# A change to a kernel

A Trainium2 kernel in Tile for eight cores. Each change is traced through the code before it is run; then its result is given, and at the end why.

## The reference

~~~python
import math
import jax, jax.numpy as jnp
from jax import lax
import numpy as np
D_MODEL = 1024
BATCH = 1
SEQ = 256
DEPTH = 2
CHUNK = 64
N_A = DEPTH // 2
N_B = DEPTH - N_A
D_FF = 2816
GMLP_WIDTH = 4 * D_MODEL
GMLP_HALF = GMLP_WIDTH // 2
GMLP_WINDOW = 128
GMLP_GROUPS = 8
GMLP_GROUP_DIM = GMLP_HALF // GMLP_GROUPS
N_HEADS = 16
HEAD_DIM = D_MODEL // N_HEADS
LEFT_CHUNKS = 8
BAND = (LEFT_CHUNKS + 1) * CHUNK
LEFT_PAD = LEFT_CHUNKS * CHUNK
MAX_REL = 4 * CHUNK
N_REL = (CHUNK - 1) + MAX_REL + 1
ALPHA = (2.0 * DEPTH) ** 0.25
BETA = (8.0 * DEPTH) ** -0.25
LN_EPS = 1e-5
N_MOD = 9
kernel_name = "hybrid_gmlp_yoco_chunk_attention_encoder"
def layer_norm(x, g, b):
    xf = x.astype(jnp.float32)
    mu = jnp.mean(xf, axis=-1, keepdims=True)
    var = jnp.mean(jnp.square(xf - mu), axis=-1, keepdims=True)
    return ((xf - mu) * lax.rsqrt(var + LN_EPS)).astype(x.dtype) * g + b
def swiglu(h, w_gu, w_down):
    gu = h @ w_gu
    g, u = jnp.split(gu, 2, axis=-1)
    return (jax.nn.silu(g) * u) @ w_down
def gmlp_mixer(h, w_in, b_in, ln_g, ln_b, w_s, b_s, w_out):
    B, S, _ = h.shape
    z = jax.nn.gelu(h @ w_in + b_in, approximate=False)
    u, v = jnp.split(z, 2, axis=-1)
    v = layer_norm(v, ln_g, ln_b)
    v = v.reshape(B, S // GMLP_WINDOW, GMLP_WINDOW, GMLP_GROUPS, GMLP_GROUP_DIM)
    t = np.arange(GMLP_WINDOW)
    mask = ((t[None, :] // CHUNK) <= (t[:, None] // CHUNK)).astype(np.float32)
    ws = w_s * jnp.asarray(mask, dtype=w_s.dtype)[None]
    s = jnp.einsum('gts,bnsgc->bntgc', ws, v) + b_s.T[None, None, :, :, None]
    return (u * s.reshape(B, S, GMLP_HALF)) @ w_out
def chunk_band_attention(h, w_q, rel_bias, w_o, k_pad, v_pad):
    B, S, _ = h.shape
    n_chunks = S // CHUNK
    q = (h @ w_q).reshape(B, n_chunks, CHUNK, N_HEADS, HEAD_DIM)
    q = jnp.transpose(q, (1, 0, 2, 3, 4))
    t = np.arange(CHUNK)
    r = np.arange(BAND)
    dist = t[:, None] + LEFT_PAD - r[None, :]
    idx = np.clip(dist, -(CHUNK - 1), MAX_REL) + (CHUNK - 1)
    bias = rel_bias[:, idx].astype(jnp.float32)
    scale = HEAD_DIM ** -0.5
    r_j = jnp.arange(BAND, dtype=jnp.int32)
    def one_chunk(args):
        n, qn = args
        start = n * CHUNK
        kn = lax.dynamic_slice_in_dim(k_pad, start, BAND, axis=1)
        vn = lax.dynamic_slice_in_dim(v_pad, start, BAND, axis=1)
        valid = (start - LEFT_PAD + r_j) >= 0
        sc = jnp.einsum('bthd,brhd->bhtr', qn, kn).astype(jnp.float32) * scale + bias
        sc = jnp.where(valid[None, None, None, :], sc, -jnp.inf)
        p = jax.nn.softmax(sc, axis=-1).astype(vn.dtype)
        return jnp.einsum('bhtr,brhd->bthd', p, vn)
    out = lax.map(one_chunk, (jnp.arange(n_chunks, dtype=jnp.int32), q))
    out = jnp.transpose(out, (1, 0, 2, 3, 4)).reshape(B, S, D_MODEL)
    return out @ w_o
def setup_float32(seed: int = 0) -> dict:
    key = jax.random.key(0)
    ks = jax.random.split(key, 24)
    D = D_MODEL
    f32 = jnp.float32
    nrm = lambda k, shape: jax.random.normal(k, shape, dtype=f32)
    v_scale = jnp.concatenate([jnp.ones((D,), f32), jnp.full((D,), BETA, f32)])
    return {
        "x": nrm(ks[0], (BATCH, SEQ, D)),
        "c": nrm(ks[1], (BATCH, D)),
        "w_ada": nrm(ks[2], (DEPTH, D, N_MOD * D)) * (0.1 * D ** -0.5),
        "b_ada": nrm(ks[3], (DEPTH, N_MOD * D)) * 0.01,
        "ln_g": 1.0 + 0.01 * nrm(ks[4], (DEPTH, 3, D)),
        "ln_b": 0.01 * nrm(ks[5], (DEPTH, 3, D)),
        "ffn_gu": nrm(ks[6], (DEPTH, 2, D, 2 * D_FF)) * D ** -0.5,
        "ffn_down": nrm(ks[7], (DEPTH, 2, D_FF, D)) * (BETA * D_FF ** -0.5),
        "gmlp_w_in": nrm(ks[8], (N_A, D, GMLP_WIDTH)) * D ** -0.5,
        "gmlp_b_in": 0.01 * nrm(ks[9], (N_A, GMLP_WIDTH)),
        "gmlp_ln_g": 1.0 + 0.01 * nrm(ks[10], (N_A, GMLP_HALF)),
        "gmlp_ln_b": 0.01 * nrm(ks[11], (N_A, GMLP_HALF)),
        "gmlp_w_s": nrm(ks[12], (N_A, GMLP_GROUPS, GMLP_WINDOW, GMLP_WINDOW)) * (0.5 * GMLP_WINDOW ** -0.5),
        "gmlp_b_s": 1.0 + 0.01 * nrm(ks[13], (N_A, GMLP_GROUPS, GMLP_WINDOW)),
        "gmlp_w_out": nrm(ks[14], (N_A, GMLP_HALF, D)) * (BETA * GMLP_HALF ** -0.5),
        "w_ada_kv": nrm(ks[15], (D, 2 * D)) * (0.1 * D ** -0.5),
        "b_ada_kv": 0.01 * nrm(ks[16], (2 * D,)),
        "w_kv": nrm(ks[17], (D, 2 * D)) * D ** -0.5 * v_scale[None, :],
        "attn_w_q": nrm(ks[18], (N_B, D, D)) * D ** -0.5,
        "attn_rel_bias": 0.5 * nrm(ks[19], (N_B, N_HEADS, N_REL)),
        "attn_w_o": nrm(ks[20], (N_B, D, D)) * (BETA * D ** -0.5),
    }
def reference_float32(x, c, w_ada, b_ada, ln_g, ln_b, ffn_gu, ffn_down,
              gmlp_w_in, gmlp_b_in, gmlp_ln_g, gmlp_ln_b, gmlp_w_s, gmlp_b_s, gmlp_w_out,
              w_ada_kv, b_ada_kv, w_kv, attn_w_q, attn_rel_bias, attn_w_o):
    B, S, D = x.shape
    c_act = jax.nn.silu(c)
    k_pad = None
    v_pad = None
    for l in range(DEPTH):
        mod = (c_act @ w_ada[l] + b_ada[l]).reshape(B, 1, N_MOD, D)
        shift = [mod[:, :, 3 * i] for i in range(3)]
        scl = [mod[:, :, 3 * i + 1] for i in range(3)]
        gate = [1.0 + mod[:, :, 3 * i + 2] for i in range(3)]
        h = x * (1.0 + scl[0]) + shift[0]
        y = swiglu(h, ffn_gu[l, 0], ffn_down[l, 0])
        x = layer_norm(ALPHA * x + 0.5 * gate[0] * y, ln_g[l, 0], ln_b[l, 0])
        h = x * (1.0 + scl[1]) + shift[1]
        if l < N_A:
            y = gmlp_mixer(h, gmlp_w_in[l], gmlp_b_in[l], gmlp_ln_g[l], gmlp_ln_b[l],
                           gmlp_w_s[l], gmlp_b_s[l], gmlp_w_out[l])
        else:
            j = l - N_A
            y = chunk_band_attention(h, attn_w_q[j], attn_rel_bias[j], attn_w_o[j], k_pad, v_pad)
        x = layer_norm(ALPHA * x + gate[1] * y, ln_g[l, 1], ln_b[l, 1])
        h = x * (1.0 + scl[2]) + shift[2]
        y = swiglu(h, ffn_gu[l, 1], ffn_down[l, 1])
        x = layer_norm(ALPHA * x + 0.5 * gate[2] * y, ln_g[l, 2], ln_b[l, 2])
        if l == N_A - 1:
            mkv = (c_act @ w_ada_kv + b_ada_kv).reshape(B, 1, 2, D)
            hkv = x * (1.0 + mkv[:, :, 1]) + mkv[:, :, 0]
            kv = hkv @ w_kv
            k = kv[..., :D].reshape(B, S, N_HEADS, HEAD_DIM)
            v = kv[..., D:].reshape(B, S, N_HEADS, HEAD_DIM)
            pad = ((0, 0), (LEFT_PAD, 0), (0, 0), (0, 0))
            k_pad = jnp.pad(k, pad)
            v_pad = jnp.pad(v, pad)
    return x
_drawn_inputs = setup_float32
def setup_float32(seed=0):
    import zlib
    import numpy as np
    out = dict(_drawn_inputs(seed))
    spreads = {}
    factors = {'b_ada': 8.0,
     'gmlp_b_in': 8.0,
     'gmlp_ln_g': 64.0,
     'gmlp_ln_b': 64.0,
     'gmlp_b_s': 54.774,
     'w_ada_kv': 5.077,
     'b_ada_kv': 27.216,
     'attn_rel_bias': 4.599}
    for name, (base, spread) in spreads.items():
        noise = np.random.default_rng([zlib.crc32(name.encode()), seed]).standard_normal(out[name].shape)
        drawn = base * np.exp(spread * noise) if base else spread * noise
        out[name] = __import__('jax').numpy.asarray(drawn.astype(out[name].dtype))
    for name, factor in factors.items():
        out[name] = (out[name] * factor).astype(out[name].dtype)
    return out
def setup_inputs():
    return {k: jnp.asarray(v).astype(jnp.bfloat16) for k, v in setup_float32(0).items()}
def reference(**inputs):
    out = reference_float32(**{k: v.astype(jnp.float32) for k, v in inputs.items()})
    return jax.tree.map(lambda v: v.astype(jnp.bfloat16), out)
~~~

## The kernel

This version passes the check below.

~~~python
import concourse.bass as bass
from concourse import mybir
F32 = mybir.dt.float32
BF16 = mybir.dt.bfloat16
ALU = mybir.AluOpType
ACT = mybir.ActivationFunctionType
AX = mybir.AxisListType
C8 = ("core_a", "core_b", "hbm")
ALPHA = (2.0 * 2) ** 0.25
EPS = 1e-5
CS = (0, 128, 224)
FF = 352
ORDER = """
mod0 A:rstd,mm0,mm1,rbc,e0,e1,mm2 vec mA A:f0,f1,e2 sx0 A:f2 w4 vec2 own0 w2 rA1 g0 pa0 pb0 A:d01,d2,evac tx1 w5 mod1 sx1
B:rstd,mm0,mm1,rbc,e0,e1,mm2 rA2 sax0 own1 B:f0,f1 A:res,sum B:e2,f2 A:zs B:d01,d2 A:z B:evac A:q B:res pg pg2 B:sum,zs A:rstd,gv
B:z gelu B:q A:gvst B:rstd mB B:gv,gvst A:gu rB1 A:gu2 B:gu g1 pa1 A:gvar B:gu2,gvar silu A:gvn fo1.0 B:gvn pb1 A:gus fo1.1 rB2
A:gd B:gus,gd A:evac p01 A:res B:evac A:sum B:res c01 g2 pa2 A:zs,z,q B:sum,zs A:rstd,mm0 B:z,q fo2.0 A:mm1 B:rstd pb2 fo2.1
A:rbc,e0,e1,mm2,f0,f1 fo2.2 B:mm0,mm1 A:e2 B:rbc,e0,e1 A:f2 mC B:mm2,f0,f1,e2 A:d01 rC1 rC2 A:d2 B:f2 A:evac B:d01 A:res B:d2,evac
p10 A:sum c10 g3 A:zs,z B:res,sum A:q,rstd,mm0,mm1 B:zs,z pa3 fo3.0 B:q pb3 A:rbc,e0,e1,mm2,f0,f1 B:rstd fo3.1 B:mm0 fo3.2 pkv
A:e2,f2 B:mm1,rbc,e0,e1,mm2,f0,f1,e2 mD kv0 B:f2 kv1 rD1 rD2 B:d01,d2,evac,res A:d01 pq A:d2,evac B:sum g4 A:res pa4 B:zs,z,q exp
A:sum,zs B:rstd,aq pb4 fo4.0 late A:z,q,rstd,aq,rbc,aqf,as0,as1 B:rbc A:at0 B:aqf,as0,as1 A:at1,ao silu2 B:at0,at1 A:aoT B:ao
A:ad,evac B:aoT p11 c11 B:ad g5 pa5 pb5 fo5.0 fo5.1 fo5.2 B:evac A:res,sum B:res A:zs,z B:sum A:q,rstd,mm0 B:zs A:mm1 B:z,q
A:rbc,e0 B:rstd,mm0 A:e1 B:mm1,rbc A:mm2,f0 B:e0,e1 A:f1 B:mm2 A:e2 B:f0,f1 A:f2,d01 B:e2 A:d2 B:f2,d01,d2 A:evac B:evac A:res
B:res A:sum B:sum A:zs,z B:zs A:q B:z A:rstd B:q,rstd A:out B:out
"""
OUTSTANDING = 4
def input_shard_spec():
    return {
        "ffn_down": (None, None, C8, None),
        "gmlp_ln_g": (None, C8),
        "gmlp_ln_b": (None, C8),
        "gmlp_w_s": (None, C8, None, None),
        "gmlp_b_s": (None, C8, None),
        "gmlp_w_out": (None, C8, None),
        "attn_w_q": (None, None, C8),
        "attn_rel_bias": (None, C8, None),
        "attn_w_o": (None, C8, None),
    }
def kernel(tc, ins, outs):
    nc = tc.nc
    out = outs[0]
    G = [list(range(8))]
    with tc.sbuf_pool(name="sb", bufs=1) as sb, tc.sbuf_pool(name="wk", bufs=1) as wk, tc.psum_pool(
        name="pa", bufs=5
    ) as pa, tc.psum_pool(name="pb", bufs=1) as pb:
        cnt = [0]
        def T(shape, dt, name="t"):
            cnt[0] += 1
            return sb.tile(shape, dt, name=f"{name}_{cnt[0]}")
        def R(shape, dt, slot):
            return sb.tile(shape, dt, name="slot_" + slot)
        def K(shape, dt, name, h="x"):
            return wk.tile(shape, dt, name=f"k_{name}_{h}")
        def P():
            return pa.tile([128, 512], F32, name="mm")
        def PS(h="x", shape=(128, 512), dt=F32):
            return pb.tile(list(shape), dt, name=f"st_{h}")
        queue = []
        def dma(out, in_):
            i = nc.sync.dma_start(out=out, in_=in_)
            if len(queue) >= OUTSTANDING:
                tc.add_manual_dep(
                    i.ins,
                    queue[-OUTSTANDING].ins.name,
                    mybir.DependencyInfo(mybir.DependencyClass.Sync, mybir.DependencyReason.DATA),
                    reason="pace",
                )
            queue.append(i)
            if later:
                o, a = later.pop(0)
                nc.sync.dma_start(out=o, in_=a)
            return i
        later = []
        def small(out, in_):
            later.append((out, in_))
        def rows(dst, r, ap, n):
            small(dst[r : r + n, :], ap.rearrange("(q p) -> q p", p=128))
        ones = T([128, 128], F32, "ones")
        nc.gpsimd.memset(ones[:], 1.0)
        identf = T([128, 128], F32, "identf")
        nc.gpsimd.affine_select(out=identf[:], in_=ones[:], pattern=[[-1, 128]], compare_op=ALU.is_equal, fill=0.0,
                                base=0, channel_multiplier=1)
        ident = T([128, 128], BF16, "ident")
        nc.vector.tensor_copy(ident[:], identf[:])
        identm = T([128, 128], BF16, "identm")
        nc.vector.tensor_scalar(identm[:], identf[:], -1.0 / 1024, None, ALU.mult)
        anti = T([128, 128], BF16, "anti")
        nc.vector.memset(anti[:], 0.0)
        for q in range(2):
            s = slice(64 * q, 64 * q + 64)
            nc.gpsimd.affine_select(out=anti[s, s], in_=ones[s, s], pattern=[[1, 64]], compare_op=ALU.is_equal,
                                    fill=0.0, base=-63, channel_multiplier=1)
        on16 = T([128, 128], BF16, "on16")
        nc.vector.memset(on16[:], 1.0)
        mean16 = T([128, 1], BF16, "mean16")
        nc.vector.memset(mean16[:], 1.0 / 1024)
        nhalf = T([128, 1], F32, "nhalf")
        nc.vector.memset(nhalf[:], -0.5)
        dummy = T([128, 1], F32, "dummy")
        eps2 = T([128, 2], F32, "eps2")
        nc.vector.memset(eps2[:, 0:1], EPS / 8)
        nc.vector.memset(eps2[:, 1:2], 0.0)
        def table(func):
            nc.scalar.activation(dummy[:], nhalf[:], func)
        r1 = T([128, 128], BF16, "r1")
        r2 = T([128, 128], BF16, "r2")
        r3 = T([128, 128], BF16, "r3")
        xt = T([128, 2, 1024], BF16, "xt")
        def vec(eng, dst, r, ap, n):
            eng.dma_start(out=dst[r : r + n, :], in_=ap.rearrange("(q p) -> q p", p=128))
        vec(nc.scalar, r1, 0, ins["c"][0], 8)
        vec(nc.scalar, r1, 8, ins["b_ada"][0], 72)
        nc.scalar.dma_start(out=xt[:, 0, :], in_=ins["x"][0, 0:128])
        table(ACT.Silu)
        pid = nc.sync.partition_id()
        pidv = nc.vector.partition_id()
        vec(nc.gpsimd, r3, 0, ins["ln_g"].rearrange("l i n -> (l i n)"), 48)
        vec(nc.gpsimd, r3, 48, ins["ln_b"].rearrange("l i n -> (l i n)"), 48)
        vec(nc.gpsimd, r3, 96, ins["gmlp_ln_g"][0], 2)
        vec(nc.gpsimd, r3, 98, ins["gmlp_ln_b"][0], 2)
        vec(nc.gpsimd, r2, 0, ins["b_ada"][1], 72)
        vec(nc.gpsimd, r2, 72, ins["gmlp_b_in"][0, 0:2048], 16)
        vec(nc.gpsimd, r2, 88, ins["b_ada_kv"], 16)
        w_ada = [ins["w_ada"][l].rearrange("(k p) n -> p k n", p=128) for l in range(2)]
        ada0 = R([128, 8, 256], BF16, "ada0")
        for k in range(0, 8, 4):
            dma(ada0[:, k : k + 4], w_ada[0][:, k : k + 4, bass.ds(pid * 256, 256)])
        def load_gu(l, i):
            wg = R([128, 8, 2, FF], BF16, "ada2" if l + i == 2 else f"gu{l}{i}")
            src = ins["ffn_gu"][l, i].rearrange("(k p) n -> p k n", p=128)
            for k in range(0, 8, 2):
                for t in range(2):
                    dma(wg[:, k : k + 2, t, :], src[:, k : k + 2, bass.ds(pid * FF + t * 2816, FF)])
            return wg
        def load_dn(l, i):
            wd = R([128, 3, 1024], BF16, "ada1" if l + i == 2 else f"dn{l}{i}")
            dsrc = ins["ffn_down"][l, i]
            if l + i == 2:
                for q in range(2):
                    dma(wd[0:32, 2, q * 512 : (q + 1) * 512], zeros[0][0:32])
            else:
                nc.vector.memset(wd[0:32, 2, :], 0.0)
            for c in range(2):
                dma(wd[:, c, :], dsrc[c * 128 : c * 128 + 128])
            dma(wd[32:128, 2, :], dsrc[256:352])
            return wd
        WG, WD = {}, {}
        zeros = []
        WG[0, 0] = load_gu(0, 0)
        ada1 = R([128, 8, 7, 128], BF16, "ada1")
        v = ada1[:].rearrange("p k q n -> p k (q n)")
        for k in range(0, 8, 2):
            dma(v[:, k : k + 2, 0:384], w_ada[0][:, k : k + 2, bass.ds(pid * 384 + 2048, 384)])
        WD[0, 0] = load_dn(0, 0)
        dma(xt[:, 1, :], ins["x"][0, 128:256])
        w_in = T([128, 8, 2, 256], BF16, "win")
        src = ins["gmlp_w_in"][0].rearrange("(k p) n -> p k n", p=128)
        for k in range(0, 8, 4):
            for t in range(2):
                dma(w_in[:, k : k + 4, t, :], src[:, k : k + 4, bass.ds(pid * 256 + t * 2048, 256)])
        binv = T([128, 256], BF16, "binv")
        small(binv[:], ins["gmlp_b_in"][0][bass.ds(pid * 256 + 2048, 256)].unsqueeze(0).broadcast_to([128, 256]))
        ws = T([128, 128], BF16, "ws")
        small(ws[:], ins["gmlp_w_s"][0, 0])
        bsb = T([128, 128], BF16, "bsb")
        small(bsb[:], ins["gmlp_b_s"][0].broadcast_to([128, 128]))
        for k in range(0, 8, 2):
            dma(v[:, k : k + 2, 384:896], w_ada[0][:, k : k + 2, bass.ds(pid * 512 + 5120, 512)])
        ada_kv = T([128, 8, 2, 128], BF16, "adakv")
        vkv = ada_kv[:].rearrange("p k q n -> p k (q n)")
        for k in range(0, 8, 4):
            dma(vkv[:, k : k + 4], ins["w_ada_kv"].rearrange("(k p) n -> p k n", p=128)[:, k : k + 4, bass.ds(pid * 256, 256)])
        w_out = T([128, 2, 1024], BF16, "wout")
        for t in range(2):
            dma(w_out[:, t, :], ins["gmlp_w_out"][0, t * 128 : (t + 1) * 128])
        WG[0, 1] = load_gu(0, 1)
        WD[0, 1] = load_dn(0, 1)
        ada2 = R([128, 8, 9, 128], BF16, "ada2")
        v2 = ada2[:].rearrange("p k q n -> p k (q n)")
        for k in range(0, 8, 2):
            dma(v2[:, k : k + 2, 0:384], w_ada[1][:, k : k + 2, bass.ds(pid * 384, 384)])
        WG[1, 0] = load_gu(1, 0)
        WD[1, 0] = load_dn(1, 0)
        w_kv = T([128, 8, 2, 128], BF16, "wkv")
        for k in range(0, 8, 4):
            for t in range(2):
                dma(w_kv[:, k : k + 4, t, :],
                    ins["w_kv"].rearrange("(k p) n -> p k n", p=128)[:, k : k + 4, bass.ds(pid * 128 + t * 1024, 128)])
        for k in range(8):
            dma(v2[:, k : k + 1, 384:1152], w_ada[1][:, k : k + 1, bass.ds(pid * 768 + 3072, 768)])
        w_q = T([128, 8, 128], BF16, "wq")
        for k in range(0, 8, 4):
            dma(w_q[:, k : k + 4], ins["attn_w_q"][0].rearrange("(k p) n -> p k n", p=128)[:, k : k + 4])
        rb = T([128, 2, 256], BF16, "rb")
        nc.vector.memset(rb[:], -1e30)
        rel = ins["attn_rel_bias"][0]
        for e in range(2):
            for q in range(2):
                n = 256 - 64 * q
                s = rel[e : e + 1, 0:n]
                small(rb[64 * q : 64 * q + 64, e, 64 * q : 256], bass.AP(tensor=s.tensor, offset=s.offset, ap=[[1, 64], [1, n]]))
        w_o = R([128, 1, 1024], BF16, "ada0")
        dma(w_o[:, 0, :], ins["attn_w_o"][0])
        bb = T([128, 1024], BF16, "bb")
        dma(bb[:], ins["ln_b"][1, 2:3, :].broadcast_to([128, 1024]))
        plan = {}
        def X(name, shape, dt):
            plan[name] = T(shape, dt, "rx")
        X("mod0", [128, 8, 2], F32)
        X("modA", [128, 8, 3], F32)
        X("modB", [128, 8, 6], F32)
        X("modC", [128, 8, 3], F32)
        X("modD", [128, 8, 6], F32)
        for h in range(2):
            X(("zk", h), [128, 8, 128], BF16)
            X(("vst", h), [128, 8, 2], F32)
            for n in range(6):
                if n < 2:
                    X(("y", n, h), [128, 8, 131], BF16)
                    X(("z", n, h), [128, 8, 128], BF16)
                else:
                    plan["y", n, h] = plan["y", n - 2, h]
                    plan["z", n, h] = plan["z", n - 2, h]
                X(("q", n, h), [128, 8, 2], F32)
        names = list(plan)
        ET = mybir.EngineType
        order = tc.manual_schedule(engines={ET.PE, ET.Activation, ET.DVE, ET.Pool})
        with tc.collective(replica_groups=G, shared_outs=[plan[n][:] for n in names], sems=len(names)) as cc, order:
            sem = dict(zip(names, cc.sems))
            def bcast(name, src):
                dst = plan[name]
                cc.remote_dma_broadcast_einops(dst[:], src, remote_sem=sem[name], repeat="R p f -> S p R f")
                cc.wait_inc(sem[name], 16, acquire=[dst[:]])
                return dst
            def a2a(name, src):
                dst = plan[name]
                cc.remote_dma_broadcast_einops(dst[:], src, remote_sem=sem[name], rearrange="R P S F -> S P R F")
                cc.wait_inc(sem[name], 16, acquire=[dst[:]])
                return dst
            pr = PS("x", (128, 128), BF16)
            nc.tensor.transpose(pr[:, 0:80], r1[0:80, :], ident[0:80, 0:80])
            ca = T([128, 8], BF16, "ca")
            nc.scalar.activation(ca[:], pr[:, 0:8], ACT.Silu)
            c1 = T([128, 72], F32, "c1")
            nc.vector.tensor_copy(c1[:], pr[:, 8:80])
            c2 = T([128, 104], F32, "c2")
            sx = T([128, 2], F32, "sx")
            junk = T([128, 1024], BF16, "junk")
            def sum_x(h):
                nc.scalar.activation(junk[:], xt[:, h, :], ACT.Copy, scale=ALPHA / 8, accum_out=sx[:, h : h + 1])
            wsrc = T([128, 512], BF16, "wsrc")
            nc.vector.memset(wsrc[:], 0.0)
            zeros.append(wsrc)
            def warm(n):
                scratch = PS() if n else None
                for _ in range(n):
                    nc.tensor.matmul(scratch[:], lhsT=ident[:], rhs=wsrc[:], start=True, stop=True)
            def filler():
                scratch = P()
                nc.tensor.matmul(scratch[:], lhsT=ident[:], rhs=wsrc[:], start=True, stop=True)
            def modmm(ps, o0, w, nq, q0=0):
                for q in range(nq):
                    for k in range(8):
                        nc.tensor.matmul(ps[:, o0 + q : o0 + q + 1], lhsT=w[:, k, (q0 + q) * 128 : (q0 + q + 1) * 128], rhs=ca[:, k : k + 1],
                                         start=k == 0, stop=k == 7)
            psx = []
            def transpose_x(h):
                ps = [pa.tile([128, 4, 128], BF16, name="mm") for _ in range(2)]
                for k in range(8):
                    nc.tensor.transpose(ps[k // 4][:, k % 4, :], xt[:, h, k * 128 : (k + 1) * 128], ident[:])
                psx.append(ps)
            xo = T([128, 2, 128], BF16, "xo")
            transpose_x(0)
            ps = PS()
            modmm(ps, 0, ada0, 2)
            m0 = T([128, 2], F32, "m0")
            nc.vector.tensor_tensor(m0[:], ps[:, 0:2], c1[:, bass.ds(pidv * 2, 2)], ALU.add)
            mr = bcast("mod0", m0[:])
            warm(7)
            M0 = T([128, 16], F32, "M0")
            nc.vector.tensor_copy(M0[:, 0:8], mr[:, 0:4, :].rearrange("p r q -> p (r q)"))
            nc.vector.tensor_scalar(M0[:, 8:16], mr[:, 4:8, :].rearrange("p r q -> p (r q)"), 1.0, None, ALU.add)
            ax = [T([128, 128], F32, "ax") for _ in range(2)]
            axA = [T([128, 128], F32, "axA") for _ in range(2)]
            axK = [T([128, 128], F32, "axK") for _ in range(2)]
            h0 = [T([128, 8, 128], BF16, "h0") for _ in range(2)]
            def modulate(h):
                for k in range(4):
                    nc.vector.tensor_scalar(h0[h][:, k, :], psx[h][0][:, k, :], M0[:, 8 + k : 9 + k], M0[:, k : k + 1], ALU.mult, ALU.add)
                    c = 4 + k
                    nc.scalar.activation(h0[h][:, c, :], psx[h][1][:, k, :], ACT.Identity, scale=M0[:, 8 + c : 9 + c], bias=M0[:, c : c + 1])
            def own_x(h):
                nc.vector.tensor_copy(xo[:, h], xt[:, h, bass.ds(pidv * 128, 128)])
                p = PS()
                nc.tensor.matmul(p[:, 0:128], lhsT=xo[:, h, :], rhs=ident[:], start=True, stop=True)
                nc.scalar.activation(ax[h][:], p[:, 0:128], ACT.Copy, scale=ALPHA)
            MOD = T([128, 18, 8], F32, "MOD")
            cv = T([128, 128], F32, "cv")
            own = T([128, 12], F32, "own")
            ga16 = T([128, 6], BF16, "ga16")
            SB = T([128, 6], F32, "SB")
            lg = cv[:, 0:48].rearrange("p (n c) -> p n c", c=8)
            lb = cv[:, 48:96].rearrange("p (n c) -> p n c", c=8)
            A, B, GB = {}, {}, {}
            def vectors():
                pc = PS("x", (128, 2, 128), BF16)
                nc.tensor.transpose(pc[:, 0, 0:100], r3[0:100, :], ident[0:100, 0:100])
                nc.tensor.transpose(pc[:, 1, 0:104], r2[0:104, :], ident[0:104, 0:104])
                nc.vector.tensor_copy(cv[:, 0:100], pc[:, 0, 0:100])
                nc.vector.tensor_copy(c2[:], pc[:, 1, 0:104])
            def vectors2():
                nc.vector.tensor_copy(own[:], cv[:, 0:96].rearrange("p (m c) -> p m c", c=8)[:, :, bass.ds(pidv, 1)].rearrange("p m o -> p (m o)"))
                a5 = T([128, 1], F32, "A5")
                nc.vector.tensor_copy(a5[:], own[:, 5:6])
                A[5] = a5
                nc.vector.tensor_scalar(ga16[:], own[:, 0:6], ALPHA / 8, None, ALU.mult)
                lbs = T([128, 6], F32, "lbs")
                nc.vector.reduce_sum(lbs[:], lb, axis=AX.X)
                p = PS()
                nc.tensor.matmul(p[:, 0:6], lhsT=ones[:], rhs=lbs[:], start=True, stop=True)
                nc.vector.tensor_scalar(SB[:], p[:, 0:6], ALPHA / 8, None, ALU.mult)
                nc.vector.tensor_scalar(own[:], own[:], ALPHA, None, ALU.mult)
            def mods(group):
                w, q0, nq, cc_, c0, m0_ = {"A": (ada1, 0, 3, c1, 16, 0), "B": (ada1, 3, 4, c1, 40, 3), "C": (ada2, 0, 3, c2, 0, 9),
                                           "D": (ada2, 3, 6, c2, 24, 12)}[group]
                ps = PS()
                modmm(ps, 0, w[:].rearrange("p k q n -> p k (q n)"), nq, q0)
                ntot = nq
                if group == "B":
                    modmm(ps, 4, vkv, 2)
                    ntot = 6
                ms = T([128, ntot], F32, "ms")
                nc.vector.tensor_tensor(ms[:, 0:nq], ps[:, 0:nq], cc_[:, bass.ds(pidv * nq + c0, nq)], ALU.add)
                if group == "B":
                    nc.vector.tensor_tensor(ms[:, 4:6], ps[:, 4:6], c2[:, bass.ds(pidv * 2 + 88, 2)], ALU.add)
                r = bcast("mod" + group, ms[:])
                def rest(first=True, second=True):
                    if first:
                        receive()
                    if second:
                        derive()
                def receive():
                    nc.vector.tensor_copy(MOD[:, m0_ : m0_ + nq, :].rearrange("p m c -> p (m c)").rearrange("p (r q) -> p r q", r=8), r[:, :, 0:nq])
                    if group == "B":
                        nc.vector.tensor_copy(MOD[:, 7:9, :].rearrange("p m c -> p (m c)").rearrange("p (r q) -> p r q", r=8), r[:, :, 4:6])
                def derive():
                    cl = {"A": [(0, 0, 1)], "B": [(1, 1, 4), ("kv", 2, 7)], "C": [(2, 2, 9)], "D": [(3, 3, 12), (4, 4, 15)]}[group]
                    for key, n, j in cl:
                        a = T([128, 1], F32, "A")
                        b = T([128, 8], F32, "B")
                        b16 = T([128, 8], BF16, "B16")
                        nc.vector.scalar_tensor_tensor(a[:], MOD[:, j + 1, bass.ds(pidv, 1)], 1.0, lg[:, n, bass.ds(pidv, 1)], ALU.add, ALU.mult)
                        nc.vector.scalar_tensor_tensor(b[:], MOD[:, j + 1, :], 1.0, lb[:, n, :], ALU.add, ALU.mult)
                        nc.vector.tensor_tensor(b16[:], b[:], MOD[:, j, :], ALU.add)
                        A[key], B[key] = a, b16
                return rest
            done = set()
            def scaled_ax(n, h):
                if (n, h) in done:
                    return
                done.add((n, h))
                nc.scalar.activation(axA[h][:], ax[h][:], ACT.Copy, scale=A[n][:])
                if n == 2:
                    nc.scalar.activation(axK[h][:], ax[h][:], ACT.Copy, scale=A["kv"][:])
            later_part = {}
            def gates(n, nk, w):
                j = {0: 0, 1: 3, 2: 6, 3: 11, 4: 14, 5: 17}[n]
                f = 1.0 if n in (1, 4) else 0.5
                g16 = K([128, 8], BF16, f"g16{n % 2}")
                nc.vector.tensor_scalar(g16[:], MOD[:, j, :], f, f, ALU.mult, ALU.add)
                gb = K([128, 1024], BF16, f"gb{n % 2}")
                GB[n] = gb
                pg = PS("x", (128, 8, 128), BF16)
                for k in range(8):
                    nc.tensor.transpose(pg[:, k, :], g16[:, k : k + 1].broadcast_to([128, 128]), ident[:])
                def part(q):
                    nc.scalar.activation(gb[:, q * 512 : (q + 1) * 512], pg[:, q * 4 : q * 4 + 4, :].rearrange("p a b -> p (a b)"), ACT.Copy)
                def fold(c):
                    nc.gpsimd.tensor_tensor(w[:, c, 512:1024], w[:, c, 512:1024], gb[:, 512:1024], ALU.mult)
                later_part[n] = part, fold
            BIAS, copies = {}, {}
            def prep_ffn(key, l, i):
                wg = WG[l, i]
                ps = PS()
                for t in range(2):
                    for c in range(3):
                        for k in range(8):
                            nc.tensor.matmul(ps[:, t * 3 + c : t * 3 + c + 1], lhsT=wg[:, k, t, CS[c] : CS[c] + 128],
                                             rhs=B[key][:, k : k + 1], start=k == 0, stop=k == 7)
                bi = T([128, 6], F32, "bi")
                BIAS[l, i] = bi
                copies[l, i] = lambda: nc.vector.tensor_copy(bi[:], ps[:, 0:6])
            def rstd(n, h, qr):
                v = K([128, 2], F32, "v1", h)
                nc.vector.reduce_sum(v[:], qr[:].rearrange("p r s -> p s r"), axis=AX.X)
                r = K([128, 1], F32, f"r{n % 2}", h)
                nc.gpsimd.tensor_tensor(r[:], v[:, 0:1], nhalf[:], ALU.pow)
                return r, v
            def start_st(n, h, r, v):
                st = K([128, 3], F32, "st3", h)
                nc.scalar.activation(st[:, 2:3], v[:, 1:2], ACT.Identity, scale=r[:], bias=SB[:, n : n + 1])
                return st
            def rstd_bc(n, h, r):
                pr = PS(h)
                nc.tensor.matmul(pr[:, 0:128], lhsT=r[:].broadcast_to([128, 128]), rhs=identf[:], start=True, stop=True)
                rbt = K([128, 128], F32, f"rbt{n % 2}", h)
                nc.vector.tensor_copy(rbt[:], pr[:, 0:128])
                return rbt
            def residual(n, h, z, rbt):
                xn = K([128, 128], F32, "xn", h)
                nc.vector.scalar_tensor_tensor(xn[:], z[:], own[:, n : n + 1], rbt[:], ALU.mult, ALU.mult)
                nc.scalar.activation(ax[h][:], xn[:], ACT.Identity, bias=own[:, 6 + n : 7 + n])
                if n + 1 in A and (n + 1 != 2 or "kv" in A):
                    scaled_ax(n + 1, h)
            def down(pd, c, nk, lhs, rhs):
                for q in range(2):
                    nc.tensor.matmul(pd[q][:], lhsT=lhs, rhs=rhs(q), start=c == 0, stop=c == nk - 1)
            def finish(n, h, st, pd, post):
                ys = K([128, 8, 131], BF16, "ys", h)
                gb = GB[n]
                pv = [p[:].rearrange("p (a b) -> p a b", a=4) for p in pd]
                gv = gb[:].rearrange("p (a b) -> p a b", a=8)
                nc.vector.scalar_tensor_tensor(ys[:, 0:4, 0:128], pv[0], 1.0, gv[:, 0:4], ALU.mult, ALU.mult, accum_out=st[:, 0:1])
                if n == 0:
                    nc.vector.scalar_tensor_tensor(ys[:, 4:8, 0:128], pv[1], 1.0, gv[:, 4:8], ALU.mult, ALU.mult, accum_out=st[:, 1:2])
                else:
                    nc.scalar.activation(ys[:, 4:8, 0:128], pv[1], ACT.Copy, accum_out=st[:, 1:2])
                nc.vector.tensor_copy(ys[:, :, 128:131], st[:].unsqueeze(1).broadcast_to([128, 8, 3]))
                yr = a2a(("y", n, h), ys[:])
                yield "evac"
                post()
                yield "res"
                py = PS(h)
                nm = K([128, 1], BF16, "nm", h)
                with nc.allow_low_precision("mean"):
                    nc.vector.reduce_sum(nm[:], yr[:, :, 128:131], axis=AX.XY)
                for r in range(8):
                    nc.tensor.matmul(py[:, 0:128], lhsT=yr[:, r, 0:128], rhs=ident[:], start=r == 0, stop=False)
                nc.tensor.matmul(py[:, 0:128], lhsT=nm[:].broadcast_to([128, 128]), rhs=identm[:], start=False, stop=True)
                yield "sum"
                scaled_ax(n, h)
                zs = K([128, 128], BF16, "zs", h)
                nc.vector.scalar_tensor_tensor(zs[:], py[:, 0:128], A[n][:], axA[h][:], ALU.mult, ALU.add)
                zr = bcast(("z", n, h), zs[:])
                yield "zs"
                z = K([128, 128], BF16, "z", h)
                nc.vector.tensor_tensor(z[:], py[:, 0:128], ax[h][:], ALU.add)
                z2 = K([128, 128], BF16, "z2", h)
                nc.vector.tensor_tensor(z2[:], z[:], z[:], ALU.mult)
                if n == 2:
                    zk = K([128, 128], BF16, "zk", h)
                    nc.vector.scalar_tensor_tensor(zk[:], py[:, 0:128], A["kv"][:], axK[h][:], ALU.mult, ALU.add)
                pq = PS(h)
                nc.tensor.matmul(pq[:, 1:2], lhsT=z[:], rhs=ga16[:, n : n + 1], start=True, stop=True)
                nc.tensor.matmul(pq[:, 0:1], lhsT=z2[:], rhs=mean16[:], start=True, stop=True)
                yield "z"
                sq = K([128, 2], F32, "sq", h)
                nc.vector.tensor_tensor(sq[:], pq[:, 0:2], eps2[:], ALU.add)
                qr = bcast(("q", n, h), sq[:])
                if n == 2:
                    at["zk", h] = bcast(("zk", h), zk[:])
                yield "q"
                return z, zr, qr
            def ffn(n, l, i, h, z, zr, qr):
                wg, wd = WG[l, i], WD[l, i]
                act = K([128, 3, 128], BF16, "act", h)
                if n > 0:
                    r, v = rstd(n - 1, h, qr)
                yield "rstd"
                def mm(c):
                    pg = P()
                    for t in range(2):
                        for k in range(8):
                            nc.tensor.matmul(pg[:, t * 128 : (t + 1) * 128], lhsT=wg[:, k, t, CS[c] : CS[c] + 128], rhs=zr[:, k, :],
                                             start=k == 0, stop=k == 7)
                    return pg
                sg, t2 = {}, {}
                def epi1(c, pg):
                    sg[c] = K([128, 128], F32, f"sg{c}", h)
                    if n == 0:
                        t2[c] = pg[:, 128:256]
                        nc.scalar.activation(sg[c][:], pg[:, 0:128], ACT.Silu)
                    else:
                        t = K([128, 2, 128], F32, f"t2{c}", h)
                        nc.vector.tensor_tensor(t[:], pg[:, 0:256].rearrange("p (a b) -> p a b", a=2),
                                                rbt[:].unsqueeze(1).broadcast_to([128, 2, 128]), ALU.mult)
                        nc.scalar.activation(sg[c][:], t[:, 0, :], ACT.Silu, bias=BIAS[l, i][:, c : c + 1])
                        t2[c] = t[:, 1, :]
                def epi2(c):
                    if n == 0:
                        nc.vector.tensor_tensor(act[:, c, :], t2[c], sg[c][:], ALU.mult)
                    else:
                        nc.vector.scalar_tensor_tensor(act[:, c, :], t2[c], BIAS[l, i][:, 3 + c : 4 + c], sg[c][:], ALU.add, ALU.mult)
                def dn(c):
                    down(pd, c, 3, act[:, c, :], lambda q: wd[:, c, q * 512 : (q + 1) * 512])
                pg = [mm(0)]
                yield "mm0"
                pg.append(mm(1))
                yield "mm1"
                if n > 0:
                    rbt = rstd_bc(n - 1, h, r)
                if n == 3:
                    at["r", h], at["rbt", h] = r, rbt
                yield "rbc"
                epi1(0, pg[0])
                yield "e0"
                epi1(1, pg[1])
                yield "e1"
                pg.append(mm(2))
                yield "mm2"
                if n > 0:
                    st = start_st(n - 1, h, r, v)
                epi2(0)
                yield "f0"
                epi2(1)
                yield "f1"
                epi1(2, pg[2])
                yield "e2"
                epi2(2)
                if n == 0:
                    st = K([128, 3], F32, "st3", h)
                    nc.scalar.activation(st[:, 2:3], sx[:, h : h + 1], ACT.Copy)
                yield "f2"
                pd = [P(), P()]
                dn(0)
                dn(1)
                yield "d01"
                dn(2)
                yield "d2"
                return (yield from finish(n, h, st, pd, lambda: residual(n - 1, h, z, rbt) if n > 0 else None))
            gm = {}
            def prep_gmlp():
                pt = PS("x", (128, 128), BF16)
                nc.tensor.transpose(pt[:], ws[:], ident[:])
                wsT = T([128, 128], BF16, "wsT")
                nc.vector.tensor_copy(wsT[:], pt[:])
                nc.vector.memset(wsT[64:128, 0:64], 0.0)
                gm["wsT"] = wsT
                ps = PS()
                nc.tensor.matmul(ps[:, 0:128], lhsT=on16[:], rhs=wsT[:], start=True, stop=True)
                E = T([128, 2, 128], F32, "E")
                for t in range(2):
                    nc.vector.scalar_tensor_tensor(E[:, t, :], ps[:, 0:128], cv[:, 98 + t : 99 + t], bsb[:], ALU.mult, ALU.add)
                gm["E"] = E
            def prep_gmlp2():
                Bb = B[0]
                ps = PS()
                for t in range(2):
                    for k in range(8):
                        nc.tensor.matmul(ps[:, t : t + 1], lhsT=w_in[:, k, 0, t * 128 : (t + 1) * 128], rhs=Bb[:, k : k + 1],
                                         start=k == 0, stop=k == 7)
                bu = T([128, 2], F32, "bu")
                nc.vector.tensor_tensor(bu[:], ps[:, 0:2], c2[:, bass.ds(pidv * 2 + 72, 2)], ALU.add)
                pv = PS()
                for k in range(8):
                    nc.tensor.matmul(pv[:, 0:256], lhsT=Bb[:, k : k + 1].broadcast_to([128, 128]), rhs=w_in[:, k, 1, :], start=k == 0, stop=k == 7)
                bv = T([128, 256], F32, "bv")
                nc.vector.tensor_tensor(bv[:], pv[:, 0:256], binv[:], ALU.add)
                gm["bu"], gm["bv"] = bu, bv
            def gmlp(h, z, zr, qr):
                rr, v1 = rstd(0, h, qr)
                yield "rstd"
                pv = P()
                for k in range(8):
                    nc.tensor.matmul(pv[:, 0:256], lhsT=zr[:, k, :], rhs=w_in[:, k, 1, :], start=k == 0, stop=k == 7)
                yield "gv"
                vb = K([128, 256], F32, "vb", h)
                nc.vector.scalar_tensor_tensor(vb[:], pv[:, 0:256], rr[:], gm["bv"][:], ALU.mult, ALU.add)
                v = K([128, 256], F32, "v", h)
                vs = K([128, 2], F32, "vs", h)
                nc.scalar.activation(v[:], vb[:], ACT.Gelu, accum_out=vs[:, 0:1])
                nc.scalar.activation(vb[:], v[:], ACT.Square, accum_out=vs[:, 1:2])
                sa = bcast(("vst", h), vs[:])
                yield "gvst"
                rbt = rstd_bc(0, h, rr)
                u = K([128, 2, 128], F32, "u", h)
                pu = P()
                for t in range(2):
                    for k in range(8):
                        nc.tensor.matmul(pu[:, t * 128 : (t + 1) * 128], lhsT=w_in[:, k, 0, t * 128 : (t + 1) * 128], rhs=zr[:, k, :],
                                         start=k == 0, stop=k == 7)
                yield "gu"
                nc.vector.tensor_tensor(u[:], pu[:, 0:256].rearrange("p (a b) -> p a b", a=2), rbt[:].unsqueeze(1).broadcast_to([128, 2, 128]), ALU.mult)
                for t in range(2):
                    nc.scalar.activation(u[:, t, :], u[:, t, :], ACT.Gelu, bias=gm["bu"][:, t : t + 1])
                st = start_st(0, h, rr, v1)
                yield "gu2"
                s2 = K([128, 2], F32, "s2", h)
                nc.vector.reduce_sum(s2[:], sa[:].rearrange("p r s -> p s r"), axis=AX.X)
                var = K([128, 1], F32, "var", h)
                nc.vector.scalar_tensor_tensor(var[:], s2[:, 0:1], -1.0 / 2048, s2[:, 0:1], ALU.mult, ALU.mult)
                nc.vector.tensor_scalar(var[:], var[:], s2[:, 1:2], 0.0, ALU.add, ALU.max)
                nc.vector.tensor_scalar(var[:], var[:], 1.0 / 2048, EPS, ALU.mult, ALU.add)
                r = K([128, 1], F32, "vr", h)
                nc.gpsimd.tensor_tensor(r[:], var[:], nhalf[:], ALU.pow)
                mv = K([128, 1], F32, "mv", h)
                nc.vector.tensor_scalar(mv[:], s2[:, 0:1], 1.0 / 2048, None, ALU.mult)
                yield "gvar"
                vn = K([128, 256], BF16, "vn", h)
                nc.vector.tensor_scalar(vn[:], v[:], mv[:], r[:], ALU.subtract, ALU.mult)
                us = K([128, 2, 128], BF16, "us", h)
                pss = P()
                for t in range(2):
                    nc.tensor.matmul(pss[:, t * 128 : (t + 1) * 128], lhsT=vn[:, t * 128 : (t + 1) * 128], rhs=gm["wsT"][:], start=True, stop=True)
                yield "gvn"
                s1 = K([128, 2, 128], F32, "s1", h)
                for t in range(2):
                    nc.vector.scalar_tensor_tensor(s1[:, t, :], pss[:, t * 128 : (t + 1) * 128], cv[:, 96 + t : 97 + t], gm["E"][:, t, :], ALU.mult, ALU.add)
                for t in range(2):
                    nc.vector.tensor_tensor(us[:, t, :], s1[:, t, :], u[:, t, :], ALU.mult)
                yield "gus"
                pd = [P(), P()]
                for c in range(2):
                    down(pd, c, 2, us[:, c, :], lambda q: w_out[:, c, q * 512 : (q + 1) * 512])
                yield "gd"
                return (yield from finish(1, h, st, pd, lambda: residual(0, h, z, rbt)))
            kT = [T([128, 128], BF16, "kT") for _ in range(2)]
            vt = [T([128, 128], BF16, "vt") for _ in range(2)]
            at = {}
            def prep_kv():
                Bb = B["kv"]
                ps = PS()
                for k in range(8):
                    nc.tensor.matmul(ps[:, 0:1], lhsT=w_kv[:, k, 0, :], rhs=Bb[:, k : k + 1], start=k == 0, stop=k == 7)
                bk = T([128, 1], F32, "bk")
                nc.vector.tensor_copy(bk[:], ps[:, 0:1])
                pv = PS()
                for k in range(8):
                    nc.tensor.matmul(pv[:, 0:128], lhsT=Bb[:, k : k + 1].broadcast_to([128, 128]), rhs=w_kv[:, k, 1, :], start=k == 0, stop=k == 7)
                bv = T([128, 128], F32, "bvv")
                nc.vector.tensor_copy(bv[:], pv[:, 0:128])
                at["bk"], at["bv"] = bk, bv
            def kv(h):
                zr, rr, rbt = at["zk", h], at["r", h], at["rbt", h]
                pk = P()
                for k in range(8):
                    nc.tensor.matmul(pk[:, 0:128], lhsT=w_kv[:, k, 0, :], rhs=zr[:, k, :], start=k == 0, stop=k == 7)
                for k in range(8):
                    nc.tensor.matmul(pk[:, 128:256], lhsT=zr[:, k, :], rhs=w_kv[:, k, 1, :], start=k == 0, stop=k == 7)
                kk = K([128, 128], F32, "kk", h)
                nc.vector.tensor_tensor(kk[:], pk[:, 0:128], rbt[:], ALU.mult)
                nc.scalar.activation(kT[h][:], kk[:], ACT.Identity, bias=at["bk"][:])
                nc.vector.scalar_tensor_tensor(vt[h][:], pk[:, 128:256], rr[:], at["bv"][:], ALU.mult, ALU.add)
            def prep_q():
                Bb = B[3]
                ps = PS()
                for k in range(8):
                    nc.tensor.matmul(ps[:, 0:1], lhsT=w_q[:, k, :], rhs=Bb[:, k : k + 1], start=k == 0, stop=k == 7)
                bq = T([128, 1], F32, "bq")
                nc.vector.tensor_scalar(bq[:], ps[:, 0:1], 0.125, None, ALU.mult)
                at["bq"] = bq
            def attn(h, z, zr, qr):
                r, v = rstd(3, h, qr)
                yield "rstd"
                pq = P()
                for k in range(8):
                    nc.tensor.matmul(pq[:, 0:128], lhsT=w_q[:, k, :], rhs=zr[:, k, :], start=k == 0, stop=k == 7)
                yield "aq"
                rbt = rstd_bc(3, h, r)
                yield "rbc"
                qf = K([128, 128], F32, "qf", h)
                nc.vector.scalar_tensor_tensor(qf[:], pq[:, 0:128], 0.125, rbt[:], ALU.mult, ALU.mult)
                q = K([128, 128], BF16, "q", h)
                nc.vector.tensor_scalar(q[:], qf[:], at["bq"][:], None, ALU.add)
                st = start_st(3, h, r, v)
                yield "aqf"
                nb = h + 1
                pe, sm = [], []
                for e in range(2):
                    p = P()
                    es = slice(e * 64, e * 64 + 64)
                    for b in range(nb):
                        o = p[:, b * 128 : (b + 1) * 128]
                        d = h - b
                        nc.tensor.matmul(o, lhsT=rb[:, e, d * 128 : (d + 1) * 128], rhs=anti[:], start=True, stop=False)
                        nc.tensor.matmul(o, lhsT=q[es, :], rhs=kT[b][es, :], start=False, stop=True)
                    mx = K([128, 1], F32, f"mx{e}", h)
                    nc.vector.reduce_max(mx[:], p[:, 0 : nb * 128], axis=AX.X, negate=True)
                    pr = K([128, 256], BF16, f"p{e}", h)
                    sme = K([128, 1], F32, f"sm{e}", h)
                    nc.scalar.activation(pr[:, 0 : nb * 128], p[:, 0 : nb * 128], ACT.Exp, bias=mx[:], accum_out=sme[:])
                    pe.append(pr)
                    sm.append(sme)
                    yield f"as{e}"
                pT = []
                for e in range(2):
                    t = K([128, 2, 128], BF16, f"pT{e}", h)
                    pp = pa.tile([128, nb, 128], BF16, name="mm")
                    for b in range(nb):
                        nc.tensor.transpose(pp[:, b, :], pe[e][:, b * 128 : (b + 1) * 128], ident[:])
                    nc.vector.tensor_copy(t[:, 0:nb, :], pp[:])
                    nc.vector.reciprocal(sm[e][:], sm[e][:])
                    pT.append(t)
                    yield f"at{e}"
                po = PS(h)
                for e in range(2):
                    es = slice(e * 64, e * 64 + 64)
                    for b in range(nb):
                        nc.tensor.matmul(po[:, es], lhsT=pT[e][:, b, :], rhs=vt[b][:, es], start=b == 0, stop=b == nb - 1)
                o = K([128, 128], BF16, "o", h)
                for e in range(2):
                    es = slice(e * 64, e * 64 + 64)
                    nc.vector.tensor_scalar(o[:, es], po[:, es], sm[e][:], None, ALU.mult)
                yield "ao"
                pt = PS(h, (128, 128), BF16)
                nc.tensor.transpose(pt[:], o[:], ident[:])
                oT = K([128, 128], BF16, "oT", h)
                nc.vector.tensor_copy(oT[:], pt[:])
                yield "aoT"
                pd = [P(), P()]
                down(pd, 0, 1, oT[:], lambda q: w_o[:, 0, q * 512 : (q + 1) * 512])
                yield "ad"
                return (yield from finish(4, h, st, pd, lambda: residual(3, h, z, rbt)))
            def final(h, z, zr, qr):
                r, v = rstd(5, h, qr)
                yield "rstd"
                pf = pa.tile([128, 8, 128], BF16, name="mm")
                for k in range(8):
                    nc.tensor.transpose(pf[:, k, :], zr[:, k, :], ident[:])
                o = K([128, 1024], BF16, "out", h)
                pv = pf[:].rearrange("p a b -> p (a b)")
                nc.vector.scalar_tensor_tensor(o[:, 0:512], pv[:, 0:512], r[:], bb[:, 0:512], ALU.mult, ALU.add)
                nc.sync.dma_start(out=out[0, h * 128 : (h + 1) * 128, 0:512], in_=o[:, 0:512])
                o2 = K([128, 512], F32, "o2")
                nc.scalar.activation(o2[:], pv[:, 512:1024], ACT.Copy, scale=r[:])
                nc.vector.tensor_tensor(o[:, 512:1024], o2[:], bb[:, 512:1024], ALU.add)
                nc.sync.dma_start(out=out[0, h * 128 : (h + 1) * 128, 512:1024], in_=o[:, 512:1024])
                yield "out"
            def stream(h):
                s = yield from ffn(0, 0, 0, h, None, h0[h], None)
                s = yield from gmlp(h, *s)
                s = yield from ffn(2, 0, 1, h, *s)
                s = yield from ffn(3, 1, 0, h, *s)
                s = yield from attn(h, *s)
                s = yield from ffn(5, 1, 1, h, *s)
                yield from final(h, *s)
            S = [stream(0), stream(1)]
            rest = {}
            def m(g):
                rest[g] = mods(g)
            def late_weights():
                WG[1, 1] = load_gu(1, 1)
                WD[1, 1] = load_dn(1, 1)
            aux = {
                "mod0": lambda: modulate(0),
                "mod1": lambda: modulate(1),
                "sx0": lambda: sum_x(0),
                "sx1": lambda: sum_x(1),
                "vec": vectors,
                "vec2": vectors2,
                "own0": lambda: (own_x(0)),
                "own1": lambda: (own_x(1)),
                "tx1": lambda: transpose_x(1),
                "sax0": lambda: scaled_ax(0, 0),
                "mA": lambda: m("A"),
                "mB": lambda: m("B"),
                "mC": lambda: m("C"),
                "mD": lambda: m("D"),
                "rA1": lambda: rest["A"](True, False),
                "rA2": lambda: rest["A"](False, True),
                "rB1": lambda: rest["B"](True, False),
                "rB2": lambda: rest["B"](False, True),
                "rC1": lambda: rest["C"](True, False),
                "rC2": lambda: rest["C"](False, True),
                "rD1": lambda: rest["D"](True, False),
                "rD2": lambda: rest["D"](False, True),
                "g0": lambda: gates(0, 3, WD[0, 0]),
                "g1": lambda: gates(1, 2, w_out),
                "g2": lambda: gates(2, 3, WD[0, 1]),
                "g3": lambda: gates(3, 3, WD[1, 0]),
                "g4": lambda: gates(4, 1, w_o),
                "g5": lambda: gates(5, 3, WD[1, 1]),
                "pg": prep_gmlp,
                "pg2": prep_gmlp2,
                "p01": lambda: prep_ffn(1, 0, 1),
                "p10": lambda: prep_ffn(2, 1, 0),
                "p11": lambda: prep_ffn(4, 1, 1),
                "pkv": prep_kv,
                "pq": prep_q,
                "kv0": lambda: kv(0),
                "kv1": lambda: kv(1),
                "c01": lambda: copies[0, 1](),
                "c10": lambda: copies[1, 0](),
                "c11": lambda: copies[1, 1](),
                "w": lambda: filler(),
                "gelu": lambda: table(ACT.Gelu),
                "silu": lambda: table(ACT.Silu),
                "silu2": lambda: table(ACT.Silu),
                "exp": lambda: table(ACT.Exp),
                "late": late_weights,
            }
            for token in ORDER.split():
                head, _, until = token.partition(":")
                if head in ("A", "B"):
                    gen = S[head == "B"]
                    for name in until.split(","):
                        got = next(gen)
                        assert got == name, (token, got)
                elif head.startswith("w") and head[1:].isdigit():
                    warm(int(head[1:]))
                elif head[:2] == "pa" or head[:2] == "pb":
                    later_part[int(head[2])][0](int(head[1] == "a"))
                elif head[:2] == "fo":
                    later_part[int(head[2])][1](int(head[4]))
                else:
                    aux[head]()
~~~

## The check

Each version is built for the chip and then run in the instruction-level simulator with its race detector on. The run must end, and the outputs must be finite and agree with the reference within bounds. A version can fail by a data race, a semaphore race, a deadlock, NaN or inf, wrong values, a read of memory that it has not written, or a refusal by the build. The simulator fills memory that was never written with NaN and refuses most reads of bytes that still belong to an earlier tile. Tile gives a tile its slot at its first write; tiles of one tag take their slots in the order in which the code first writes them, while other ready work may be reordered; a deadlock over slots is found when the kernel is built.

## Change 1, to the kernel above

~~~diff
--- before.py
+++ after.py
@@ -18,10 +18,10 @@
 A:rbc,e0,e1,mm2,f0,f1 fo2.2 B:mm0,mm1 A:e2 B:rbc,e0,e1 A:f2 mC B:mm2,f0,f1,e2 A:d01 rC1 rC2 A:d2 B:f2 A:evac B:d01 A:res B:d2,evac
 p10 A:sum c10 g3 A:zs,z B:res,sum A:q,rstd,mm0,mm1 B:zs,z pa3 fo3.0 B:q pb3 A:rbc,e0,e1,mm2,f0,f1 B:rstd fo3.1 B:mm0 fo3.2 pkv
 A:e2,f2 B:mm1,rbc,e0,e1,mm2,f0,f1,e2 mD kv0 B:f2 kv1 rD1 rD2 B:d01,d2,evac,res A:d01 pq A:d2,evac B:sum g4 A:res pa4 B:zs,z,q exp
-A:sum,zs B:rstd,aq pb4 fo4.0 late A:z,q,rstd,aq,rbc,aqf,as0,as1 B:rbc A:at0 B:aqf,as0,as1 A:at1,ao silu2 B:at0,at1 A:aoT B:ao
-A:ad,evac B:aoT p11 c11 B:ad g5 pa5 pb5 fo5.0 fo5.1 fo5.2 B:evac A:res,sum B:res A:zs,z B:sum A:q,rstd,mm0 B:zs A:mm1 B:z,q
-A:rbc,e0 B:rstd,mm0 A:e1 B:mm1,rbc A:mm2,f0 B:e0,e1 A:f1 B:mm2 A:e2 B:f0,f1 A:f2,d01 B:e2 A:d2 B:f2,d01,d2 A:evac B:evac A:res
-B:res A:sum B:sum A:zs,z B:zs A:q B:z A:rstd B:q,rstd A:out B:out
+A:sum,zs B:rstd,aq A:z,q B:rbc,aqf A:rstd,aq B:as0,as1 A:rbc,aqf B:at0,at1 A:as0,as1 B:ao A:at0 B:aoT A:at1 fo4.0 pb4 A:ao
+B:ad,evac A:aoT late p11 B:res A:ad,evac B:sum c11 g5 pa5 B:zs,z A:res,sum B:q,rstd,mm0,mm1 A:zs,z silu2 pb5 fo5.0 fo5.1 fo5.2
+A:q,rstd,mm0,mm1,rbc,e0,e1 B:rbc A:mm2,f0 B:e0,e1 A:f1 B:mm2 A:e2 B:f0,f1 A:f2,d01 B:e2 A:d2 B:f2,d01,d2 A:evac B:evac A:res B:res
+A:sum B:sum A:zs,z B:zs A:q B:z A:rstd B:q,rstd A:out B:out
 """
 OUTSTANDING = 4
 def input_shard_spec():
~~~

### Trace

1. The only hunk rewrites the tail of `ORDER` from `A:sum,zs B:rstd,aq`. It re-interleaves both attention streams, swaps `pb4 fo4.0` into `fo4.0 pb4` and puts both later, moves `late` from before attention to just before `p11`, and moves `silu2`, `pb5` and `fo5.*`. Touched: tag `mm` (5 PSUM slots), `st_x`, `st_0`, `st_1`, `gb0`, `gb1`, slots `ada1` and `ada2`, and the order of collectives. No shape, index or operand changes.

2. Do the yields still match `assert got == name`? B reads rstd,aq | rbc,aqf | as0,as1 | at0,at1 | ao | aoT | ad,evac | res | sum | zs,z | q, which is `attn` then `finish`. It continues rstd,mm0,mm1 | rbc | e0,e1 | mm2 | f0,f1 | e2 | f2,d01,d2 | evac through q, then rstd, out. A starts at sum,zs,z,q of n=3, then gives the same attention list, ffn list and final. No name is missing or doubled.

3. Does `fo4.0` before `pb4` read an unwritten gate? `pa4` calls part(1), since `int(head[1] == "a")` is 1, and writes `gb[:, 512:1024]`. fold reads exactly `gb[:, 512:1024]`, and `pa4` stands earlier, before `exp`. `pb4` writes columns 0:512, first needed by `ys[:, 0:4, 0:128]` in `B:evac`, which comes later. `fo4.0` also precedes `B:ad`, the first reader of folded `w_o`.

4. Is `st_x` (one slot) held safely? g4's `pg` is read by `pa4` and `pb4`; between them only `PS(h)` tiles of tags st_0 and st_1 are made. Then p11 writes `ps`, c11 reads it; between them run B:res, A:ad,evac and B:sum, none using st_x. g5 follows, then pa5 and pb5, again with only st_0 and st_1 between. Every previous tile's last reader is issued before the next first write.

5. Could the five `mm` slots deadlock? Before the hunk both n=3 pd pairs have been read by evac: 0 live. B:aq makes 1; B:aqf reads it: 0. A:aq makes 1; B:as0 and as1 each go 2 then back to 1; A:aqf leaves 0. B's at tiles, A's as tiles and at tiles are each read inside their token. B:ad makes 2, evac frees both; A likewise. B:mm0,mm1 gives 2; A:mm0,mm1 gives 4; A:e0,e1 leaves 2. A:mm2 gives 3, B:e0,e1 leaves 1, B:mm2 gives 2, A:e2 leaves 1. A:d01 gives 3, B:e2 leaves 2, B:d01 gives 4, both evacs leave 0, and `pf` adds one at a time. The peak is 4. Strict rotation holds too: with B0,B1,A0,A1,A2 in s0..s4, B2 takes s0, freed by B:e0, and B's pd reach s3,s4, freed by A:e1 and A:e2.

6. Are `WG[1, 1]` and `WD[1, 1]` set before use? `late` precedes p11, g5's lambda, and the B:q,rstd and A:q,rstd entries where `ffn` evaluates `WG[l, i]`. The slot writes into ada2 and ada1 replace weights last read in `mD` and `mB`, long before. fo5.* follows late, pa5 and precedes A:d01. c11 precedes B:e0 and A:e0, which read BIAS. The PE may stall at p11 on these loads, a cost in time; the loads wait only on earlier items, `queue[-OUTSTANDING]` included.

7. Can a peer overwrite a receive buffer early, as y4 shares with y2 and z5 with z3? A peer sends y4 for half h only after z3 from every core for that half, which follows the sender's y3 sum and hence y2's reads. z5 follows y5 from every core, sent after aq read z3. These chains are per half, so interleaving leaves them intact; each name has its own semaphore.

8. Per-half tags: `st3`, written at aqf, is read at evac before the next f0; `rbt1` of n=3 is read at res and is not rewritten after it, and `z` of n=3 is read at res before being rewritten. Shared `gb1` is rewritten at pa5, after all n=3 evacs. `silu2` only runs a dummy activation. A:as and B:as read kT and vt set by kv0 and kv1 earlier.

9. Every dependency points backwards in the listed order, so no wait cycle forms. The riskiest access is fold 4 ahead of `pb4`, closed by `w[:, c, 512:1024], gb[:, 512:1024]` with `pa4` already issued. The forecast is a pass.

Verdict before the run: it passes the check (chance of passing: 91 in 100).

### Result

The version gave wrong values.

~~~text
AssertionError: relative error 4.899655e-02 > 2e-2
assert 0.048996552021645226 < 0.02
~~~

## Trying a fix

The message gives only a relative error of 4.899655e-02 against the bound 2e-2. The trace missed the list `later`: `small()` only appends, and each `dma()` issues one entry. The four `rb` pieces are queued just before the `dma()` calls of `w_o` and `bb`, which issue the two with `e` = 0. Both pieces with `e` = 1 stay queued until `load_gu(1, 1)` inside `late`. Change 1 moved `late` behind `B:as0,as1` and `A:as0,as1`, so every matmul on `rb[:, 1, ...]` reads the memset's -1e30. In fp32 that absorbs the scores, and the softmax of that head is finite but nearly uniform, with masked keys included. The repair must issue both pieces before `B:as1` and `A:as1`. Emptying `later` after `bb` does so and leaves the new place of `late`; no other small load remains queued there.

~~~diff
--- before.py
+++ after.py
@@ -204,4 +204,7 @@
         bb = T([128, 1024], BF16, "bb")
         dma(bb[:], ins["ln_b"][1, 2:3, :].broadcast_to([128, 1024]))
+        while later:
+            o, a = later.pop(0)
+            nc.sync.dma_start(out=o, in_=a)
         plan = {}
         def X(name, shape, dt):
~~~

Both remaining `rb` writes now precede `as1` in the code, so Tile makes the bias matmuls wait for them, and `late` finds `later` empty. Two DMAs follow `bb` without the pacing dependency, as other small loads already do. They need no new tile, PSUM slot or remote semaphore. A second fault in the new interleaving could still be hidden, but the slots, gates and receive buffers recount cleanly, so a pass is likely. Chance of passing: 94 in 100.

The patched version passed the check.

The run confirms that emptying `later` after `bb` cures the fault; the patched version was not run on a chip. All of change 1's order stays. The patch changes only the place of two small loads, which now follow `bb` at once instead of riding on `late`; no small load carries the pacing dependency in either place. The try's "nearly uniform" was too weak: every score of that head comes to the same value, about -1e30, so its softmax is uniform over the keys it covers. Queuing the `rb` loads ahead of an earlier weight load would serve too. The run does not test each part of the new order alone.

## Why change 1 failed

The deciding rule comes from the code: an entry in `later` becomes a DMA only when some later `dma()` call pops it, so a token that calls `dma()` also carries queued entries, one for each call.

Before the change, `late` stood ahead of `A:as0,as1` and `B:as0,as1`, and its first two calls in `load_gu(1, 1)` issued the leftovers in time. After it, the memset gave the early reads defined bytes, and Tile ordered the late write after them, so neither NaN nor a race arose. A chip would be harmed too: the program itself puts the loads after their readers.

The trace in hindsight. Step 6 judged `late` only as the loader of `WG[1, 1]` and `WD[1, 1]` and called the PE's stall on those loads "a cost in time". It quoted `queue[-OUTSTANDING]` from `dma` but passed over the lines below it, `if later:` and `o, a = later.pop(0)`, so the side effect of moving a `dma()` call went unchecked.

Step 8 checked the score matmuls for kT and vt, and never for `rb`, their one operand that a DMA loads. Its claim that the `as` tokens read vt is also false, though harmless: only `ao` reads vt, and kv0 and kv1 still stand earlier. Comparing the number of `small(rb[...` calls with the `dma()` calls left at setup would have shown the leftover entries.

Step 9's "Every dependency points backwards in the listed order" is false for data: the wanted write of `rb[:, 1]` stood after its reads. Step 1's list of touched buffers also lacks `rb`. Its "from before attention" is inexact too: `late` stood after `B:rstd,aq`, which is already attention, but before every score. Step 4's claims that only `st_0` and `st_1` tiles are made between `pa4` and `pb4`, and between `pa5` and `pb5`, are false as written, since `mm` tiles are made there too; they hold for the pool `pb`, and `st_x` is safe. The slot counts of step 5 stand, peak 4 included.

To carry over. When a change moves a block that calls a helper with a deferred queue, count the entries still pending at that point and find who reads their destinations. A memset destination hides a late load as finite wrong values.
